# Row normalisation before the PE transposes in the PLE and final norms, replacing the scaled-identity matmuls

A Trainium2 kernel in raw Bass, reviewed for correctness before it was run.

## The reference

~~~python
import jax, jax.numpy as jnp
from jax import lax
import numpy as np
D_MODEL = 1024
BATCH = 1
SEQ = 512
DEPTH = 1
PLE_DIM = 256
ATTN_HEADS = 8
ATTN_HEAD_DIM = 64
ATTN_WIDTH = ATTN_HEADS * ATTN_HEAD_DIM
Q_BLOCK = 128
CONV_WIDTH = ATTN_WIDTH
CONV_K = 3
N_BRANCH = 2
PEER_HEADS = 8
PEER_NKEYS = 128
PEER_N_EXPERTS = PEER_NKEYS * PEER_NKEYS
PEER_QDIM = 256
PEER_HALF = PEER_QDIM // 2
PEER_TOPK = 16
TOKEN_CHUNK = 128
EPS = 1e-6
IN_SIZES = [ATTN_WIDTH, ATTN_WIDTH, ATTN_WIDTH, ATTN_HEADS,
            CONV_WIDTH, CONV_WIDTH, CONV_WIDTH, D_MODEL, D_MODEL]
IN_TOTAL = sum(IN_SIZES)
IN_SPLITS = np.cumsum(IN_SIZES)[:-1].tolist()
kernel_name = "fox_shortconv_peer_hybrid"
def rmsnorm(x, g):
    xf = x.astype(jnp.float32)
    y = xf * lax.rsqrt(jnp.mean(xf * xf, axis=-1, keepdims=True) + EPS) * g.astype(jnp.float32)
    return y.astype(x.dtype)
def forgetting_attention(q, k, v, f_logit):
    B, S, H, Dh = q.shape
    nb = S // Q_BLOCK
    log_f = jax.nn.log_sigmoid(f_logit.astype(jnp.float32))
    c = jnp.cumsum(log_f, axis=1).transpose(0, 2, 1)
    qb = q.reshape(B, nb, Q_BLOCK, H, Dh).transpose(1, 0, 3, 2, 4)
    cqb = c.reshape(B, H, nb, Q_BLOCK).transpose(2, 0, 1, 3)
    kt = k.transpose(0, 2, 1, 3)
    vt = v.transpose(0, 2, 1, 3)
    k_pos = jnp.arange(S)
    scale = ATTN_HEAD_DIM ** -0.5
    def block(args):
        qi, cqi, i = args
        logits = (jnp.einsum('bhqd,bhkd->bhqk', qi, kt).astype(jnp.float32) * scale
                  + cqi[..., :, None] - c[:, :, None, :])
        q_pos = i * Q_BLOCK + jnp.arange(Q_BLOCK)
        mask = k_pos[None, :] <= q_pos[:, None]
        logits = jnp.where(mask, logits, -jnp.inf)
        w = jax.nn.softmax(logits, axis=-1)
        return jnp.einsum('bhqk,bhkd->bhqd', w.astype(vt.dtype), vt)
    out = lax.map(block, (qb, cqb, jnp.arange(nb)))
    return out.transpose(1, 0, 3, 2, 4).reshape(B, S, H * Dh)
def causal_depthwise_conv(z, w):
    C = z.shape[-1]
    return lax.conv_general_dilated(
        z, w[:, None, :].astype(z.dtype), window_strides=(1,),
        padding=[(CONV_K - 1, 0)], dimension_numbers=('NWC', 'WIO', 'NWC'),
        feature_group_count=C)
def peer(h, w_q, k1, k2, u, v):
    B, S, D = h.shape
    q = jnp.einsum('bsd,dhe->bshe', h, w_q)
    s1 = jnp.einsum('bshe,hne->bshn', q[..., :PEER_HALF], k1).astype(jnp.float32)
    s2 = jnp.einsum('bshe,hne->bshn', q[..., PEER_HALF:], k2).astype(jnp.float32)
    v1, i1 = lax.top_k(s1, PEER_TOPK)
    v2, i2 = lax.top_k(s2, PEER_TOPK)
    cand_s = (v1[..., :, None] + v2[..., None, :]).reshape(B, S, PEER_HEADS, PEER_TOPK * PEER_TOPK)
    cand_i = (i1[..., :, None] * PEER_NKEYS + i2[..., None, :]).reshape(B, S, PEER_HEADS, PEER_TOPK * PEER_TOPK)
    top_s, top_j = lax.top_k(cand_s, PEER_TOPK)
    ids = jnp.take_along_axis(cand_i, top_j, axis=-1)
    gates = jax.nn.softmax(top_s, axis=-1)
    T = B * S
    nc = T // TOKEN_CHUNK
    hf = h.reshape(nc, TOKEN_CHUNK, D)
    idf = ids.reshape(nc, TOKEN_CHUNK, PEER_HEADS, PEER_TOPK)
    gf = gates.reshape(nc, TOKEN_CHUNK, PEER_HEADS, PEER_TOPK)
    def chunk(args):
        hc, ic, gc = args
        u_sel = u[ic]
        act = jax.nn.gelu(jnp.einsum('td,thkd->thk', hc, u_sel), approximate=False)
        wgt = gc.astype(hc.dtype) * act
        return jnp.einsum('thk,thkd->td', wgt, v[ic])
    return lax.map(chunk, (hf, idf, gf)).reshape(B, S, D)
def setup_inputs(seed: int = 0) -> dict:
    key = jax.random.key(seed)
    ks = jax.random.split(key, 20)
    D = D_MODEL
    f32 = jnp.float32
    nrm = lambda k, shape, s: jax.random.normal(k, shape, f32) * s
    return {
        "x": nrm(ks[0], (BATCH, SEQ, D), 1.0),
        "p": nrm(ks[1], (DEPTH, BATCH, SEQ, PLE_DIM), 1.0),
        "g_mix": 1.0 + nrm(ks[2], (DEPTH, D), 0.02),
        "w_in": nrm(ks[3], (DEPTH, D, IN_TOTAL), D ** -0.5),
        "b_f": jax.random.uniform(ks[4], (DEPTH, ATTN_HEADS), f32, 1.0, 6.0),
        "conv_w": nrm(ks[5], (DEPTH, CONV_K, CONV_WIDTH), CONV_K ** -0.5),
        "w_branch": nrm(ks[6], (DEPTH, N_BRANCH, ATTN_WIDTH, D), ATTN_WIDTH ** -0.5),
        "w_out": nrm(ks[7], (DEPTH, D, D), D ** -0.5),
        "g_ffn": 1.0 + nrm(ks[8], (DEPTH, D), 0.02),
        "w_peer_q": nrm(ks[9], (DEPTH, D, PEER_HEADS, PEER_QDIM), D ** -0.5),
        "peer_k1": nrm(ks[10], (DEPTH, PEER_HEADS, PEER_NKEYS, PEER_HALF), PEER_HALF ** -0.5),
        "peer_k2": nrm(ks[11], (DEPTH, PEER_HEADS, PEER_NKEYS, PEER_HALF), PEER_HALF ** -0.5),
        "peer_u": nrm(ks[12], (DEPTH, PEER_N_EXPERTS, D), D ** -0.5),
        "peer_v": nrm(ks[13], (DEPTH, PEER_N_EXPERTS, D), PEER_HEADS ** -0.5),
        "g_ple": 1.0 + nrm(ks[14], (DEPTH, D), 0.02),
        "w_ple_gate": nrm(ks[15], (DEPTH, D, D), D ** -0.5),
        "w_ple_proj": nrm(ks[16], (DEPTH, PLE_DIM, D), PLE_DIM ** -0.5),
        "g_final": 1.0 + nrm(ks[17], (D,), 0.02),
    }
def reference(x, p, g_mix, w_in, b_f, conv_w, w_branch, w_out, g_ffn, w_peer_q,
              peer_k1, peer_k2, peer_u, peer_v, g_ple, w_ple_gate, w_ple_proj, g_final):
    B, S, D = x.shape
    for i in range(DEPTH):
        h = rmsnorm(x, g_mix[i])
        proj = h @ w_in[i]
        q, k, v, f_logit, gb, gc_in, xc, g_attn, g_conv = jnp.split(proj, IN_SPLITS, axis=-1)
        attn = forgetting_attention(
            q.reshape(B, S, ATTN_HEADS, ATTN_HEAD_DIM),
            k.reshape(B, S, ATTN_HEADS, ATTN_HEAD_DIM),
            v.reshape(B, S, ATTN_HEADS, ATTN_HEAD_DIM),
            f_logit + b_f[i])
        conv = gb * causal_depthwise_conv(gc_in * xc, conv_w[i])
        branches = jnp.stack([attn, conv], axis=0)
        y_br = jnp.einsum('nbsc,ncd->nbsd', branches, w_branch[i])
        gates = jax.nn.sigmoid(jnp.stack([g_attn, g_conv], axis=0))
        merged = jnp.sum(gates * y_br, axis=0)
        x = x + merged @ w_out[i]
        x = x + peer(rmsnorm(x, g_ffn[i]), w_peer_q[i], peer_k1[i], peer_k2[i], peer_u[i], peer_v[i])
        ple_gate = jax.nn.sigmoid(rmsnorm(x, g_ple[i]) @ w_ple_gate[i])
        x = x + ple_gate * (p[i] @ w_ple_proj[i])
    return rmsnorm(x, g_final)
_drawn_inputs = setup_inputs
def setup_inputs(seed=0):
    import zlib
    import numpy as np
    out = dict(_drawn_inputs(seed))
    spreads = {}
    factors = {'g_ple': 42.925, 'g_final': 8.249}
    for name, (base, spread) in spreads.items():
        noise = np.random.default_rng([zlib.crc32(name.encode()), seed]).standard_normal(out[name].shape)
        drawn = base * np.exp(spread * noise) if base else spread * noise
        out[name] = __import__('jax').numpy.asarray(drawn.astype(out[name].dtype))
    for name, factor in factors.items():
        out[name] = (out[name] * factor).astype(out[name].dtype)
    return out
~~~

## The kernel before

This version passed the check below.

Parts that the change does not touch are left out, as marked.

~~~python
from contextlib import ExitStack
import concourse.bass as bass
from concourse import mybir
F32 = mybir.dt.float32
F32R = mybir.dt.float32r
BF16 = mybir.dt.bfloat16
U32 = mybir.dt.uint32
ALU = mybir.AluOpType
ACT = mybir.ActivationFunctionType
AX = mybir.AxisListType
P = 128
T = 512
TT = T // P
D = 1024
DC = D // P
HEADS = 8
PAIRS = HEADS // 2
HD = 64
CW = 512
CC = CW // P
TAPS = 3
PH = 8
NK = 128
TOPK = 16
HK = PH * TOPK
EPS = 1e-6
MASKED = -3.0e38
UW = 1024
U_V = 0
U_MIX = U_V + 4
N_MIX = 5 * PAIRS
U_MERGE = U_MIX + N_MIX
N_MERGE = 3 * DC
U_OUT = U_MERGE + N_MERGE
U_PQ = U_OUT + DC
N_PQ = 2 * PH
U_DENSE = U_PQ + N_PQ
GB = 8
GROUPS = NK // GB
EARLY = GROUPS - 1
DENSE = T - P
GATE_BUFS = 2
SC = 1
SCORE_BUFS = 6
LOW_LAG = 1
ROUTE_U = 32
TAIL_U = 18
LAST = 4
RING = 8
TILE_ORDER = (1, 2, 3, 0)
BATCH = 16
BATCHES = HK // BATCH
ROWS = 8
ROW_LAG = 5
U_V0 = U_DENSE + NK
U_PLE = U_DENSE + 2 * NK
U_GATE = U_PLE + 3
N_UNITS = U_GATE + DC
END_ORDER = (1, 2, 0, 3)
RAW = 4
SL = 8
MIX = ["q", "k"]
for _i in range(PAIRS):
    MIX += ["C", "x"] + (["q", "k"] if _i < PAIRS - 1 else []) + ["B"]
PAIR_CHUNKS = [36, 36, 40, 32]
AHEAD = 6
# ... lines 67 to 72 left out
GT = 32
CH = T // GT
QUAD = 4
QUADS = DENSE // QUAD
CHUNKS = DENSE // GT
HOTS = 4
HOTS = 4
# ... lines 80 to 95 left out
EXP_AT = (7, 13, 18, 23)
CHOSEN_AT = (9, 15, 21)
def peer_block_kernel(nc, xT, pT, stream, w_f, b_f, conv_w, gains, keysT, gate_dram, gelu_dram, outT):
    ctx = ExitStack()
    with ctx:
        def sb(name, shape, dt, where=ctx):
            return where.enter_context(nc.sbuf_tensor(name, shape, dt))
        score_dram = nc.dram_tensor("score_dram", (NK, P, T), F32, kind="Internal").ap()
        def sem(name):
            return ctx.enter_context(nc.semaphore(name))
# ... lines 106 to 193 left out
        rank = sb("rank", [P, 2, HK], U32, rs)
        rankb = sb("rankb", [P, 2, HK], BF16, rs)
        onehot = sb("onehot", [P, HK, TOPK], BF16, rs)
        gsum = sb("gsum", [P, 2, PH], F32, rs)
        chosen = sb("chosen", [P, 2, 3, HK], F32, rs)
        rs.close()
        gs = ExitStack()
        hot2 = sb("hot2", [P, HOTS, QUAD, NK], F32R, gs)
        hot1 = sb("hot1", [P, HOTS, QUAD, 2, NK], F32R, gs)
        stage = sb("stage", [P, 2, NK, GT], F32, gs)
        gs.close()
        rt.close()
        ex = ExitStack()
        gate = sb("gate", [P, GATE_BUFS, CHUNKS, GB, GT], F32, ex)
        score_in = sb("score_in", [P, SCORE_BUFS, SC, DENSE], F32, ex)
        act_h = sb("act_h", [P, RING, DENSE], F32R, ex)
        act_l = sb("act_l", [P, RING, DENSE], F32R, ex)
        sparse_sum = sb("sparse_sum", [P, D], F32, ex)
        scaled = sb("scaled", [P, TT, P], F32, ex)
        ex.close()
        pl = ExitStack()
        hf2 = sb("hf2", [P, 2, T], F32, pl)
        sg = sb("sg", [P, 2, T], F32, pl)
        upd = sb("upd", [P, 2, T], F32, pl)
        emb1 = sb("emb1", [P, TT, T], F32, pl)
        squares = sb("squares", [P, D], F32, pl)
        outb = sb("outb", [P, 4, T], F32, pl)
        pl.close()
        emb = [gout, emb1]
        xt = [sparse_sum[:]] + [x[:, 2 * t:2 * t + 2, :].rearrange("p a t -> p (a t)") for t in range(1, TT)]
        pairs = [ctx.enter_context(nc.psum_tensor(f"pair{b}", [P, D], F32)) for b in range(4)]
        psum = [pairs[b // 2][:, b % 2 * T:(b % 2 + 1) * T] for b in range(8)]
        x_in = [sem(f"x_in{i}") for i in range(4)]
        const_in = sem("const_in")
        keys_in = sem("keys_in")
        raw_in = [sem(f"raw_in{i}") for i in range(RAW)]
        hi_done = sem("hi_done")
        lo_done = sem("lo_done")
        unit_used = sem("unit_used")
        consts = sem("consts")
        consts2 = sem("consts2")
        sq_ready = sem("sq_ready")
        sq_used = sem("sq_used")
        sum_ready = sem("sum_ready")
        std_ready = sem("std_ready")
        diag_ready = sem("diag_ready")
        row_ready = sem("row_ready")
        hf_ready = sem("hf_ready")
# ... lines 242 to 282 left out
        quad_done = sem("quad_done")
        quad_out = sem("quad_out")
        stage_out = [sem(f"stage_out{i}") for i in range(2)]
        score_kept = [sem(f"score_kept{i}") for i in range(4)]
        early_done = sem("early_done")
        low_own = sem("low_own")
        picks_in = [sem(f"picks_in{i}") for i in range(BATCHES)]
        rows_in = [sem(f"rows_in{i}") for i in range(ROWS)]
        pick_ready = sem("pick_ready")
        pick_gelu = sem("pick_gelu")
        pick_weight = sem("pick_weight")
        row_added = sem("row_added")
        x_turned = sem("x_turned")
        sum_copied = sem("sum_copied")
        v_done = sem("v_done")
        x_copied = sem("x_copied")
        squared2 = sem("squared2")
        std2_ready = sem("std2_ready")
        diag2_ready = sem("diag2_ready")
        turned2 = sem("turned2")
        hf2_ready = sem("hf2_ready")
        hh2_ready = sem("hh2_ready")
        hl2_ready = sem("hl2_ready")
        emb_ready = sem("emb_ready")
        emb_out = sem("emb_out")
        gate_ready = sem("gate_ready")
        sg_ready = sem("sg_ready")
        upd_ready = sem("upd_ready")
        x3_ready = sem("x3_ready")
        squared3 = sem("squared3")
        bias_ready = sem("bias_ready")
        std3_ready = sem("std3_ready")
        diag3_ready = sem("diag3_ready")
        turned3 = sem("turned3")
        score_back = [sem(f"score_back{i}") for i in range(SCORE_BUFS)]
        gate_in = [sem(f"gate_in{i}") for i in range(GATE_BUFS)]
        gelu_done = sem("gelu_done")
        wcopy = sem("wcopy")
        rows_ready = sem("rows_ready")
        wf_split = sem("wf_split")
        w_done = sem("w_done")
        wsplit = sem("wsplit")
        out_ready = sem("out_ready")
        stored = [sem(f"stored{i}") for i in range(4)]
        dve_own = sem("dve_own")
        block = ctx.enter_context(nc.Block())
        def by_act(m):
            return sum(k in "qkC" for k in MIX[:m])
        def by_dve(m):
            return sum(k in "xB" for k in MIX[:m])
        def wait_mix_out(eng, m):
# ... lines 334 to 337 left out
        def wait_low(eng, n):
            if low_by_dve(n):
                eng.wait_ge(low_own, lows_before(n + 1, True))
            else:
                eng.wait_ge(lo_done, lows_before(n + 1, False))
        @block.sync
        def _(sp):
# ... lines 345 to 362 left out
            for n in range(N_UNITS):
# ... lines 364 to 376 left out
                elif n >= U_GATE:
# ... lines 378 to 380 left out
                    sp.dma_start(raw[:, n % RAW, :].rearrange("p (j w) -> p j w", j=4),
                                 part.rearrange("j p w -> p j w")).then_inc(raw_in[n % RAW], 16)
                else:
                    sp.dma_start(raw[:, n % RAW, :], stream[n]).then_inc(raw_in[n % RAW], 16)
# ... lines 385 to 393 left out
        def _(pool):
            nc.gpsimd.memset(mean_w[:], 1.0 / D).then_inc(consts, 1)
            nc.gpsimd.memset(ones[:], 1.0).then_inc(consts, 1)
            nc.gpsimd.memset(eps[:], EPS).then_inc(consts, 1)
            nc.gpsimd.memset(ident[:], 0.0).then_inc(consts, 1)
            nc.gpsimd.memset(tri[:], 1.0).then_inc(consts, 1)
            nc.gpsimd.memset(mask[:], 0.0).then_inc(consts, 1)
# ... lines 401 to 407 left out
            nc.gpsimd.iota(iota_nk[:], pattern=[[1, NK]], base=0, channel_multiplier=0,
                           allow_small_or_imprecise_dtypes=True).then_inc(consts2, 1)
            nc.gpsimd.iota(iota_k[:], pattern=[[1, TOPK]], base=0, channel_multiplier=0,
                           allow_small_or_imprecise_dtypes=True).then_inc(consts2, 1)
            nc.gpsimd.iota(token[:], pattern=[[0, 1]], base=0, channel_multiplier=1,
                           allow_small_or_imprecise_dtypes=True).then_inc(consts2, 1)
            def low(n):
                if low_by_dve(n):
# ... lines 416 to 419 left out
            def low_gates(q):
                pool.wait_ge(high_ready, q + 1)
                equal = hot1[:, q % HOTS, :, 1, :]
                nc.gpsimd.tensor_tensor(equal, equal.bitcast(F32), gT_l[:, QUAD * q:QUAD * (q + 1)].bitcast(F32).unsqueeze(2)
                                        .to_broadcast([P, QUAD, NK]), ALU.mult).then_inc(hot_ready, 1)
            for n in range(U_DENSE + ROUTE_U + SL):
                if n == U_DENSE + ROUTE_U + SL - 2:
# ... lines 427 to 460 left out
        def _(pe):
# ... lines 462 to 544 left out
            for pair in range(PAIRS):
                for s in range(2 * TT):
# ... lines 547 to 558 left out
                    nc.tensor.matmul(psum[3 + g % 2][:, 0:(qi + 1) * P], qa[rows(e), pair % 2, e, qi * P:(qi + 1) * P],
                                     ka[rows(e), pair % 2, e, 0:(qi + 1) * P], start=True, stop=True).then_inc(logits_ready, 1)
                    if g >= 2:
                        transposes(g - 2)
# ... lines 563 to 628 left out
            def chosen_transposed(r):
                tt = TILE_ORDER[r]
                for k in range(3):
                    pe.wait_ge(chosen_ready, 3 * r + k + 1)
                    nc.tensor.transpose(psum[4 + k][:, tt * P:(tt + 1) * P], chosen[:, r % 2, k, :], ident[:]).then_inc(chT_ready, 1)
            pe.wait_ge(sc_out, N_PQ)
            for u in range(ROUTE_U):
# ... lines 636 to 671 left out
                    pe.wait_ge(sum_copied, 1)
                    turn_x(2, 2)
            def block_values(b, tile):
                at = slice((tile - 1) * P, tile * P)
                for half in range(2):
                    cols = slice(half * T, (half + 1) * T)
                    last = three(pairs[tile][:, cols], act_h[:, b % RING, at], act_l[:, b % RING, at],
                                 wh[:, (U_V0 + b) % SL, cols], wl[:, (U_V0 + b) % SL, cols], False, b == NK - 1)
                return last
            for b in range(NK - LAST):
                wait_low(pe, U_V0 + b)
                pe.wait_ge(wsplit, b + 1)
                for tile in range(1, TT):
                    if b == 0 and tile == TT - 1:
                        pe.wait_ge(wsplit, RING)
                        turn_x(tile, tile)
                    last = block_values(b, tile)
                last.then_inc(unit_used, 1)
            def turn_scaled(tile, pair, done):
                for c in range(DC):
                    last = nc.tensor.matmul(pairs[pair][:, c * P:(c + 1) * P], xt[tile][:, c * P:(c + 1) * P], scaled[:, tile, :],
                                            start=True, stop=True)
                    if c % 4 == 3:
                        last.then_inc(done, 1)
            def turn2(i):
                tile = END_ORDER[i]
                pe.wait_ge(diag2_ready, tile + 1)
                if i >= 2:
                    pe.wait_ge(hf2_ready, 2 * (i - 1))
                elif i == 0:
                    pe.wait_ge(wsplit, NK)
                turn_scaled(tile, i % 2, turned2)
            for tile in range(1, TT):
                for b in range(NK - LAST, NK):
                    if tile == 1:
                        wait_low(pe, U_V0 + b)
                        pe.wait_ge(wsplit, b + 1)
                    last = block_values(b, tile)
                    if tile == TT - 1:
                        last.then_inc(unit_used, 1)
                    elif b == NK - 1:
                        last.then_inc(v_done, 1)
                if tile > 1:
                    pe.wait_ge(x_copied, tile - 1)
                    turn2(tile - 2)
            pe.wait_ge(row_added, HK)
            turn2(2)
            def weights(part, n, parts, k, order):
                return part[:, n % SL, :].rearrange(order, j=4, k=parts)[:, k]
            def embedding(half, tile):
# ... lines 722 to 739 left out
                    turn2(3)
            def ple_gate(half, i):
                tile, step = END_ORDER[i], TT * half + i
                cols = slice(tile * P, (tile + 1) * P)
                if half == 0:
                    pe.wait_ge(hl2_ready, 2 * (i + 1))
                if step >= 2:
                    pe.wait_ge(sg_ready, step - 1)
                bank = psum[6 + step % 2].rearrange("p (j w) -> p j w", j=4)
                for c in range(DC):
                    n = U_GATE + 4 * half + c // 2
                    if i == 0 and c % 2 == 0:
                        wait_low(pe, n)
                    last = three(bank, hh[:, c, cols], hl[:, c, cols],
                                 weights(wh, n, 2, c % 2, "p (j k w) -> p k j w"), weights(wl, n, 2, c % 2, "p (j k w) -> p k j w"),
                                 c == 0, c == DC - 1)
                last.then_inc(gate_ready, 1)
            def turn3(i):
                pe.wait_ge(diag3_ready, i + 1)
                if i >= 2:
                    pe.wait_ge(out_ready, 2 * (i - 1))
                turn_scaled(END_ORDER[i], i % 2, turned3)
            for half in range(2):
                for i in range(TT):
                    ple_gate(half, i)
                    if half == 1 and i == 2:
                        turn3(0)
                        turn3(1)
            turn3(2)
            turn3(3)
        @block.scalar
        def _(act):
            for dst, src in ((gain, gains), (wf, w_f), (bfb, b_f), (convw, conv_w)):
                act.dma_start(dst[:], src).then_inc(const_in, 16)
            def high(n):
                act.wait_ge(raw_in[n % RAW], 16 * (n // RAW + 1))
                nc.scalar.activation(wh[:, n % SL, :], raw[:, n % RAW, :], ACT.Copy).then_inc(hi_done, 1)
            def next_high(n):
                if n + SL < N_UNITS:
                    act.wait_ge(unit_used, n + 1)
# ... lines 780 to 787 left out
            def norm(k, hfb, highs=()):
                root(k)
                for c in range(DC):
                    act.wait_ge(hf_ready, DC * k + c + 1)
                    nc.scalar.activation(hh[:, c, :], hfb[:, c % 2, :], ACT.Copy).then_inc(hh_ready, 1)
                    for after, n in highs:
                        if after == c:
# ... lines 795 to 809 left out
            act.wait_ge(f_ready, 1)
            nc.scalar.activation(f_row[:], psum[4][0:HEADS, :], ACT.Copy).then_inc(f_out, 1)
            act.wait_ge(f_abs, 1)
            nc.scalar.activation(fe[:], fa[:], ACT.Exp, scale=-1.0).then_inc(f_exp, 1)
            act.wait_ge(f_exp, 1)
            nc.scalar.activation(fa[:], fe[:], ACT.Ln, bias=ones[:, 0:1]).then_inc(f_ln, 1)
# ... lines 816 to 824 left out
            def mix_out(m):
# ... lines 826 to 828 left out
                if kind == "C":
                    if pair >= 1:
                        act.wait_ge(mix_dve, 2 * pair - 1)
                    nc.scalar.activation(c_in, psum[m % 3][:], ACT.Copy).then_inc(mix_act, 1)
                    return
                dst = qa if kind == "q" else ka
# ... lines 835 to 849 left out
            def probs_out(g):
# ... lines 851 to 853 left out
                qi = g % TT
                nc.scalar.activation(probsT[:, 0:(qi + 1) * P], psum[5][:, 0:(qi + 1) * P], ACT.Copy).then_inc(pT_out, 1)
            for pair in range(PAIRS):
                for s in range(2 * TT):
# ... lines 858 to 890 left out
            for c in range(DC):
# ... lines 892 to 895 left out
                act.wait_ge(mg_out, c + 1)
                nc.scalar.activation(hh[:, c, :], merged[:, c, :], ACT.Copy).then_inc(mh_ready, 1)
            act.dma_start(keys[:], keysT).then_inc(keys_in, 16)
            for c in range(DC):
# ... lines 900 to 905 left out
            def score_out(n):
# ... lines 907 to 909 left out
                nc.scalar.activation(scores[:, n % 2], psum[2 + n % 2][:].rearrange("p (t n) -> p t n", t=TT),
                                     ACT.Copy).then_inc(sc_out, 1)
            for n in range(N_PQ):
                act.wait_ge(unit_used, U_PQ + n + 1)
                if n >= 2:
                    act.wait_ge(sc_ready, n - 1)
                nc.scalar.activation(qT[:, n % 2, :], psum[n % 2][:], ACT.Copy).then_inc(pq_out, 1)
                next_high(U_PQ + n)
                if n >= 1:
                    score_out(n - 1)
            score_out(N_PQ - 1)
            def scores_out(u):
                act.wait_ge(unit_used, U_DENSE + u + 1)
                if u >= 4:
                    act.wait_ge(score_kept[u % 4], 16 * (u // 4))
                nc.scalar.activation(gout[:, u % 4, :], psum[u % 2][:], ACT.Copy).then_inc(early_done, 1)
                next_high(U_DENSE + u)
                act.wait_ge(early_done, u + 1)
                act.dma_start(score_dram[u], gout[:, u % 4, :]).then_inc(score_kept[u % 4], 16)
            for u in range(ROUTE_U):
# ... lines 930 to 934 left out
                if u == CHOSEN_AT[-1] + 1:
                    act.wait_ge(chT_ready, 3 * (TT - 1))
                    for dst, bank in ((i1T, 4), (i2T, 5), (gT, 6), (gT_h, 6)):
                        nc.scalar.activation(dst[:], psum[bank][:, P:], ACT.Copy).then_inc(chT_out, 1)
            for q in range(QUADS):
                chunk, k = divmod(q, GT // QUAD)
# ... lines 941 to 968 left out
            def high_act(b):
# ... lines 970 to 972 left out
                if b >= RING:
                    act.wait_ge(unit_used, U_V0 + b - RING + 1)
                nc.scalar.activation(act_h[:, b % RING, :], act_bank(b), ACT.Copy).then_inc(wcopy, 1)
            for u in range(NK - TAIL_U, NK):
                scores_out(u)
                if u == NK - TAIL_U + 2:
                    act.wait_ge(x_turned, 1)
                    for par in range(2):
                        act.wait_ge(stage_out[par], 16 * (CHUNKS // 2))
                    nc.scalar.activation(sparse_sum[:], pairs[2][:], ACT.Copy).then_inc(sum_copied, 1)
                step = u - NK
                if step >= -RING:
# ... lines 985 to 989 left out
            for step in range(NK):
                high_act(step + RING)
                gelu(step + RING + 2)
                for batch in batch_at(step):
                    act.wait_ge(picks_in[batch], 16 * BATCH)
                    part = slice(BATCH * batch, BATCH * (batch + 1))
                    nc.scalar.activation(picked[:, part], picked[:, part], ACT.Gelu).then_inc(pick_gelu, 1)
                if step < NK - RING:
                    next_high(U_V0 + step)
            def std_of(tile):
                if tile == 0:
                    act.wait_ge(row_added, HK)
                else:
                    act.wait_ge(x_copied, tile)
                    act.wait_ge(squared2, tile)
                nc.scalar.activation(squares[:], xt[tile], ACT.Square, accum_out=ssq2[:, tile:tile + 1]).then_inc(squared2, 1)
                act.wait_ge(squared2, tile + 1)
                nc.scalar.activation(std2[:, tile:tile + 1], ssq2[:, tile:tile + 1], ACT.Sqrt, bias=eps[:],
                                     scale=1.0 / D).then_inc(std2_ready, 1)
            def high2(i):
                cols = slice(END_ORDER[i] * P, (END_ORDER[i] + 1) * P)
                for half in range(2):
                    act.wait_ge(hf2_ready, 2 * i + half + 1)
                    nc.scalar.activation(hh[:, 4 * half:4 * (half + 1), cols],
                                         hf2[:, half, :].rearrange("p (c t) -> p c t", c=4), ACT.Copy).then_inc(hh2_ready, 1)
            def embeddings(half):
                for tile in range(TT):
                    i = TT * half + tile
                    act.wait_ge(emb_ready, i + 1)
                    nc.scalar.activation(emb[half][:, tile, :], psum[4 + i % 2], ACT.Copy).then_inc(emb_out, 1)
            std_of(0)
            for n in range(U_PLE - SL, U_PLE - LAST):
                next_high(n)
            std_of(1)
            std_of(2)
            high2(0)
            for n in range(U_PLE - LAST, U_PLE):
                next_high(n)
            std_of(3)
            high2(1)
            embeddings(0)
            high2(2)
            embeddings(1)
            high2(3)
            act.wait_ge(emb_ready, 2 * TT)
            for n in range(U_PLE, U_GATE):
                high(n + SL)
            def std3_of(i):
                act.wait_ge(squared3, TT + i + 1)
                nc.scalar.activation(std3[:, i:i + 1], ssq3[:, 1, i:i + 1], ACT.Sqrt, bias=bias3[:, i:i + 1],
                                     scale=1.0 / D).then_inc(std3_ready, 1)
            for step in range(2 * TT):
                half, i = divmod(step, TT)
                nc.scalar.activation(spare[:, step:step + 1], eps[:], ACT.Sigmoid)
                act.wait_ge(gate_ready, step + 1)
                if step >= 2:
                    act.wait_ge(upd_ready, step - 1)
                nc.scalar.activation(sg[:, step % 2, :], psum[6 + step % 2], ACT.Sigmoid).then_inc(sg_ready, 1)
                if step == 2 * TT - 1:
                    nc.scalar.activation(spare[:, 2 * TT:], eps[:], ACT.Sqrt)
                act.wait_ge(x3_ready, step + 1)
                if step >= 1:
                    act.wait_ge(squared3, step)
                nc.scalar.activation(squares[:, 0:T], xt[END_ORDER[i]][:, half * T:(half + 1) * T], ACT.Square,
                                     accum_out=ssq3[:, half, i:i + 1]).then_inc(squared3, 1)
                if step == TT + 1:
                    act.wait_ge(bias_ready, 1)
                    std3_of(0)
                    std3_of(1)
                elif step > TT + 1:
                    std3_of(i)
        @block.vector
        def _(dve):
            chain = [0]
            def mark(ins):
                chain[0] += 1
                ins.then_inc(dve_own, 1)
            def link(ins):
                mark(ins)
                dve.wait_ge(dve_own, chain[0])
            def add_square(k, sqb, c):
                dve.wait_ge(sq_ready, DC * k + c + 1)
                if c == 0:
                    nc.vector.tensor_copy(rstd[:], sqb[:, 0, :]).then_inc(sq_used, 1)
                else:
                    dve.wait_ge(sq_used, DC * k + c)
                    nc.vector.tensor_tensor(rstd[:], rstd[:], sqb[:, c % 2, :], ALU.add).then_inc(sq_used, 1)
            def norm(k, hfb):
                dve.wait_ge(std_ready, k + 1)
                link(nc.vector.reciprocal(factor[:], factor[:]))
                for tt in range(TT):
                    nc.vector.tensor_scalar(rstd[:, tt * P:(tt + 1) * P], ident[:], factor[:, tt:tt + 1], None,
                                            ALU.mult).then_inc(diag_ready, 1)
                dve.wait_ge(row_ready, k + 1)
                if k == 3:
                    for c in range(DC):
                        nc.vector.scalar_tensor_tensor(out=outb[:, c, :], in0=x[:, c, :], scalar=gain[:, k, c:c + 1],
                                                       in1=psum[7][:], op0=ALU.mult, op1=ALU.mult).then_inc(out_ready, 1)
                    return
                for c in range(DC + 1):
                    if c < DC:
                        if c >= 2:
                            dve.wait_ge(h_ready, DC * k + c - 1)
                        nc.vector.scalar_tensor_tensor(out=hfb[:, c % 2, :], in0=x[:, c, :], scalar=gain[:, k, c:c + 1],
                                                       in1=psum[7][:], op0=ALU.mult, op1=ALU.mult).then_inc(hf_ready, 1)
                    if c >= 1:
                        dve.wait_ge(hf_ready, DC * k + c)
# ... lines 1097 to 1123 left out
            nc.vector.tensor_copy(cum[:], psum[5][0:HEADS, :]).then_inc(cum_out, 1)
            nc.vector.tensor_scalar(ncum[:], psum[5][0:HEADS, :], -1.0, None, ALU.mult).then_inc(cum_out, 1)
            def mix_out(m):
                kind, pair = MIX[m], (m - 2) // 5
                dve.wait_ge(unit_used, U_MIX + m + 1)
                if kind == "x":
                    dve.wait_ge(mix_act, by_act(m))
                    nc.vector.tensor_tensor(z[:, TAPS - 1:], psum[m % 3][:], c_in, ALU.mult).then_inc(mix_dve, 1)
                    dve.wait_ge(mix_dve, by_dve(m) + 1)
                    link(nc.vector.tensor_scalar(cv, z[:, 2:2 + T], convw[:, 2, pair:pair + 1], None, ALU.mult))
# ... lines 1134 to 1136 left out
                    return
                nc.vector.tensor_tensor(cv, psum[m % 3][:], cv, ALU.mult).then_inc(mix_dve, 1)
                dve.wait_ge(mix_dve, by_dve(m) + 1)
                link(nc.vector.tensor_copy(conv_h[:, pair, :], cv))
# ... lines 1141 to 1147 left out
            for pair in range(PAIRS):
                for s in range(2 * TT):
# ... lines 1150 to 1159 left out
                    nc.vector.tensor_reduce(nmax[:, g % 3:g % 3 + 1], bank[:, 0:(qi + 1) * P], AX.X, ALU.max,
                                            negate=True).then_inc(max_ready, 1)
                    dve.wait_ge(exp_done, g + 1)
                    link(nc.vector.reciprocal(rsum[:, g % 3:g % 3 + 1], rsum[:, g % 3:g % 3 + 1]))
                    row = probs[g % 3][:, 0:(qi + 1) * P]
                    nc.vector.tensor_scalar(row, row, rsum[:, g % 3:g % 3 + 1], None, ALU.mult).then_inc(probs_ready, 1)
                    if pair >= 1 and s == 3:
                        pair_done(pair - 1)
# ... lines 1168 to 1189 left out
            norm(1, hf1)
            def best(rows):
                own = [0] * len(rows)
                for step in range(5):
# ... lines 1194 to 1209 left out
            for r, tt in enumerate(TILE_ORDER):
# ... lines 1211 to 1239 left out
                nc.vector.tensor_tensor(chosen[:, r % 2, 2, :].rearrange("p (h k) -> p h k", h=PH), top[:],
                                        gsum[:, 0, :].unsqueeze(2).to_broadcast([P, PH, TOPK]),
                                        ALU.mult).then_inc(chosen_ready, 1)
            mine = chosen[:, (TT - 1) % 2]
            dve.wait_ge(chosen_ready, 3 * TT)
            link(nc.vector.scalar_tensor_tensor(out=picked[:], in0=mine[:, 0, :], scalar=float(NK), in1=mine[:, 1, :],
                                                op0=ALU.mult, op1=ALU.add))
            dve.wait_ge(consts2, 6)
            nc.vector.tensor_scalar(row_at[:], picked[:], float(NK * U_V0), None, ALU.add).then_inc(pick_ready, 1)
            nc.vector.tensor_scalar(score_at[:], picked[:], float(T), token[:, 0:1], ALU.mult, ALU.add).then_inc(pick_ready, 1)
            nc.vector.tensor_copy(pick_g[:], mine[:, 2, :]).then_inc(pick_ready, 1)
            dve.wait_ge(pick_ready, 3)
            dve.wait_ge(chT_out, 4)
            link(nc.vector.tensor_tensor(gT_l[:], gT[:], gT_h[:].bitcast(F32), ALU.subtract))
            def one_hots(q):
# ... lines 1255 to 1262 left out
                nc.vector.tensor_tensor(hot1[:, q % HOTS, :, 0, :], equal.bitcast(F32),
                                        gT_h[:, at].bitcast(F32).unsqueeze(2).to_broadcast([P, QUAD, NK]),
                                        ALU.mult).then_inc(high_ready, 1)
            for q in range(HOTS):
                one_hots(q)
# ... lines 1268 to 1281 left out
            def weigh(b):
# ... lines 1283 to 1288 left out
                bank = act_bank(b).rearrange("p (c t) -> p c t", c=CHUNKS)
                nc.vector.tensor_tensor(bank, bank, gate[:, g % GATE_BUFS, :, j, :], ALU.mult).then_inc(w_done, 1)
            def low_act(b):
                if b >= NK:
# ... lines 1293 to 1300 left out
            def add_row(k):
# ... lines 1302 to 1306 left out
                nc.vector.scalar_tensor_tensor(out=sparse_sum[:], in0=rows[:, k % ROWS, :], scalar=pick_w[:, k:k + 1],
                                               in1=sparse_sum[:], op0=ALU.mult, op1=ALU.add).then_inc(row_added, 1)
            weigh(0)
            for b in range(RING):
                weigh(b + 1)
                low_act(b)
            for step in range(NK):
                weigh(step + RING + 1)
                low_act(step + RING)
                for batch in batch_at(step):
                    dve.wait_ge(pick_gelu, batch + 1)
                    part = slice(BATCH * batch, BATCH * (batch + 1))
                    nc.vector.tensor_tensor(pick_w[:, part], picked[:, part], pick_g[:, part], ALU.mult).then_inc(pick_weight, 1)
                if LOW_LAG <= step < NK - SL + LOW_LAG:
                    low(U_V0 + SL + step - LOW_LAG)
                for k in rows_at(step - ROW_LAG):
                    dve.wait_ge(pick_weight, k // BATCH + 1)
                    add_row(k)
            def copy_x(tile):
                if tile == TT - 1:
                    dve.wait_ge(unit_used, U_PLE)
                else:
                    dve.wait_ge(v_done, tile)
                nc.vector.tensor_copy(xt[tile], pairs[tile][:]).then_inc(x_copied, 1)
            def scale2(tile):
                dve.wait_ge(std2_ready, tile + 1)
                link(nc.vector.reciprocal(std2[:, tile:tile + 1], std2[:, tile:tile + 1]))
                nc.vector.tensor_scalar(scaled[:, tile, :], ident[:], std2[:, tile:tile + 1], None, ALU.mult).then_inc(diag2_ready, 1)
            def gained(bank, k, half):
                return (bank.rearrange("p (c t) -> p c t", c=4),
                        gain[:, k, 4 * half:4 * (half + 1)].unsqueeze(2).to_broadcast([P, 4, P]))
            def split2(i):
                cols = slice(END_ORDER[i] * P, (END_ORDER[i] + 1) * P)
                for half in range(2):
                    dve.wait_ge(turned2, 2 * i + half + 1)
                    if i >= 1:
                        dve.wait_ge(hl2_ready, 2 * (i - 1) + half + 1)
                    bank, g = gained(psum[2 * (i % 2) + half], 2, half)
                    nc.vector.tensor_tensor(hf2[:, half, :].rearrange("p (c t) -> p c t", c=4), bank, g, ALU.mult).then_inc(hf2_ready, 1)
                for half in range(2):
                    dve.wait_ge(hh2_ready, 2 * i + half + 1)
                    high = hh[:, 4 * half:4 * (half + 1), cols].bitcast(F32)
                    nc.vector.tensor_tensor(hl[:, 4 * half:4 * (half + 1), cols], hf2[:, half, :].rearrange("p (c t) -> p c t", c=4),
                                            high, ALU.subtract).then_inc(hl2_ready, 1)
            scale2(0)
            for n in range(U_PLE, U_PLE + LAST):
                low(n)
            copy_x(1)
            scale2(1)
            copy_x(2)
            scale2(2)
            split2(0)
            copy_x(3)
            for n in range(U_PLE + LAST, U_PLE + SL):
                low(n)
            split2(1)
            scale2(3)
            split2(2)
            split2(3)
            for n in range(U_PLE + SL, N_UNITS):
                low(n)
            def scale3(i):
                dve.wait_ge(std3_ready, i + 1)
                link(nc.vector.reciprocal(std3[:, i:i + 1], std3[:, i:i + 1]))
                nc.vector.tensor_scalar(scaled[:, END_ORDER[i], :], ident[:], std3[:, i:i + 1], None, ALU.mult).then_inc(diag3_ready, 1)
            def out(i):
                for half in range(2):
                    k = 2 * i + half
                    dve.wait_ge(turned3, k + 1)
                    if k >= 4:
                        dve.wait_ge(stored[k % 4], 16)
                    bank, g = gained(psum[2 * (i % 2) + half], 3, half)
                    nc.vector.tensor_tensor(outb[:, k % 4, :].rearrange("p (c t) -> p c t", c=4), bank, g, ALU.mult).then_inc(out_ready, 1)
            for step in range(2 * TT):
                half, i = divmod(step, TT)
                tile = END_ORDER[i]
                dve.wait_ge(sg_ready, step + 1)
                dve.wait_ge(emb_out, 2 * TT)
                if step >= 2:
                    dve.wait_ge(x3_ready, step - 1)
                nc.vector.tensor_tensor(upd[:, step % 2, :], sg[:, step % 2, :], emb[half][:, tile, :], ALU.mult).then_inc(upd_ready, 1)
                dve.wait_ge(upd_ready, step + 1)
                part = xt[tile][:, half * T:(half + 1) * T]
                nc.vector.tensor_tensor(part, part, upd[:, step % 2, :], ALU.add).then_inc(x3_ready, 1)
                if step == TT - 1:
                    dve.wait_ge(squared3, TT)
                    nc.vector.tensor_scalar(bias3[:], ssq3[:, 0, :], 1.0 / D, EPS, ALU.mult, ALU.add).then_inc(bias_ready, 1)
                elif step == TT + 1:
                    scale3(0)
# ... lines 1396 to 1434 left out
def kernel(**inputs):
# ... lines 1436 to 1453 left out
    args = {n: nc.dram_tensor(n, v.shape, mybir.dt.from_np(v.dtype), kind="ExternalInput").ap() for n, v in arrays.items()}
    gate_dram = nc.dram_tensor("gate_dram", (CH, P, NK, GT), F32, kind="Internal").ap()
    gelu_dram = nc.dram_tensor("gelu_dram", (GB * EARLY, P, T), F32, kind="Internal").ap()
    outT = nc.dram_tensor("outT", (DC, P, T), F32, kind="ExternalOutput").ap()
# ... lines 1458 to 1461 left out
~~~

## The change

The last two norms used to scale and turn each token tile in one step, as a full fp32 matmul against an identity scaled by the reciprocal deviation. This version scales the token rows first and turns them with plain PE transposes against the constant `ident`. For the PLE norm, VectorE writes the scaled rows to `normed`, two buffers laid over `sg` and `upd`, which are idle then. For the final norm the rows are scaled in place, the first half on VectorE and the second on ScalarE, and the `scaled` buffer goes away.

~~~diff
--- before.py
+++ after.py
@@ -208,9 +208,8 @@
         score_in = sb("score_in", [P, SCORE_BUFS, SC, DENSE], F32, ex)
         act_h = sb("act_h", [P, RING, DENSE], F32R, ex)
         act_l = sb("act_l", [P, RING, DENSE], F32R, ex)
         sparse_sum = sb("sparse_sum", [P, D], F32, ex)
-        scaled = sb("scaled", [P, TT, P], F32, ex)
         ex.close()
         pl = ExitStack()
         hf2 = sb("hf2", [P, 2, T], F32, pl)
         sg = sb("sg", [P, 2, T], F32, pl)
@@ -219,8 +218,9 @@
         squares = sb("squares", [P, D], F32, pl)
         outb = sb("outb", [P, 4, T], F32, pl)
         pl.close()
         emb = [gout, emb1]
+        normed = [sg[:].rearrange("p a t -> p (a t)"), upd[:].rearrange("p a t -> p (a t)")]
         xt = [sparse_sum[:]] + [x[:, 2 * t:2 * t + 2, :].rearrange("p a t -> p (a t)") for t in range(1, TT)]
         pairs = [ctx.enter_context(nc.psum_tensor(f"pair{b}", [P, D], F32)) for b in range(4)]
         psum = [pairs[b // 2][:, b % 2 * T:(b % 2 + 1) * T] for b in range(8)]
         x_in = [sem(f"x_in{i}") for i in range(4)]
@@ -297,9 +297,9 @@
         v_done = sem("v_done")
         x_copied = sem("x_copied")
         squared2 = sem("squared2")
         std2_ready = sem("std2_ready")
-        diag2_ready = sem("diag2_ready")
+        normed2 = sem("normed2")
         turned2 = sem("turned2")
         hf2_ready = sem("hf2_ready")
         hh2_ready = sem("hh2_ready")
         hl2_ready = sem("hl2_ready")
@@ -311,9 +311,10 @@
         x3_ready = sem("x3_ready")
         squared3 = sem("squared3")
         bias_ready = sem("bias_ready")
         std3_ready = sem("std3_ready")
-        diag3_ready = sem("diag3_ready")
+        rstd3_ready = sem("rstd3_ready")
+        normed3 = sem("normed3")
         turned3 = sem("turned3")
         score_back = [sem(f"score_back{i}") for i in range(SCORE_BUFS)]
         gate_in = [sem(f"gate_in{i}") for i in range(GATE_BUFS)]
         gelu_done = sem("gelu_done")
@@ -686,22 +687,20 @@
                         pe.wait_ge(wsplit, RING)
                         turn_x(tile, tile)
                     last = block_values(b, tile)
                 last.then_inc(unit_used, 1)
-            def turn_scaled(tile, pair, done):
+            def turn(rows, pair, done):
                 for c in range(DC):
-                    last = nc.tensor.matmul(pairs[pair][:, c * P:(c + 1) * P], xt[tile][:, c * P:(c + 1) * P], scaled[:, tile, :],
-                                            start=True, stop=True)
+                    last = nc.tensor.transpose(pairs[pair][:, c * P:(c + 1) * P], rows[:, c * P:(c + 1) * P], ident[:])
                     if c % 4 == 3:
                         last.then_inc(done, 1)
             def turn2(i):
-                tile = END_ORDER[i]
-                pe.wait_ge(diag2_ready, tile + 1)
+                pe.wait_ge(normed2, i + 1)
                 if i >= 2:
                     pe.wait_ge(hf2_ready, 2 * (i - 1))
                 elif i == 0:
                     pe.wait_ge(wsplit, NK)
-                turn_scaled(tile, i % 2, turned2)
+                turn(normed[i % 2], i % 2, turned2)
             for tile in range(1, TT):
                 for b in range(NK - LAST, NK):
                     if tile == 1:
                         wait_low(pe, U_V0 + b)
@@ -754,12 +753,12 @@
                                  weights(wh, n, 2, c % 2, "p (j k w) -> p k j w"), weights(wl, n, 2, c % 2, "p (j k w) -> p k j w"),
                                  c == 0, c == DC - 1)
                 last.then_inc(gate_ready, 1)
             def turn3(i):
-                pe.wait_ge(diag3_ready, i + 1)
+                pe.wait_ge(normed3, 2 * (i + 1))
                 if i >= 2:
                     pe.wait_ge(out_ready, 2 * (i - 1))
-                turn_scaled(END_ORDER[i], i % 2, turned3)
+                turn(xt[END_ORDER[i]], i % 2, turned3)
             for half in range(2):
                 for i in range(TT):
                     ple_gate(half, i)
                     if half == 1 and i == 2:
@@ -1037,8 +1036,12 @@
             def std3_of(i):
                 act.wait_ge(squared3, TT + i + 1)
                 nc.scalar.activation(std3[:, i:i + 1], ssq3[:, 1, i:i + 1], ACT.Sqrt, bias=bias3[:, i:i + 1],
                                      scale=1.0 / D).then_inc(std3_ready, 1)
+            def second_half(i):
+                act.wait_ge(rstd3_ready, i + 1)
+                part = xt[END_ORDER[i]][:, T:D]
+                nc.scalar.activation(part, part, ACT.Copy, scale=std3[:, i:i + 1]).then_inc(normed3, 1)
             for step in range(2 * TT):
                 half, i = divmod(step, TT)
                 nc.scalar.activation(spare[:, step:step + 1], eps[:], ACT.Sigmoid)
                 act.wait_ge(gate_ready, step + 1)
@@ -1055,10 +1058,13 @@
                 if step == TT + 1:
                     act.wait_ge(bias_ready, 1)
                     std3_of(0)
                     std3_of(1)
+                    second_half(0)
+                    second_half(1)
                 elif step > TT + 1:
                     std3_of(i)
+                    second_half(i)
         @block.vector
         def _(dve):
             chain = [0]
             def mark(ins):
@@ -1327,12 +1333,15 @@
                     dve.wait_ge(unit_used, U_PLE)
                 else:
                     dve.wait_ge(v_done, tile)
                 nc.vector.tensor_copy(xt[tile], pairs[tile][:]).then_inc(x_copied, 1)
-            def scale2(tile):
+            def scale2(i):
+                tile = END_ORDER[i]
                 dve.wait_ge(std2_ready, tile + 1)
                 link(nc.vector.reciprocal(std2[:, tile:tile + 1], std2[:, tile:tile + 1]))
-                nc.vector.tensor_scalar(scaled[:, tile, :], ident[:], std2[:, tile:tile + 1], None, ALU.mult).then_inc(diag2_ready, 1)
+                if i >= 2:
+                    dve.wait_ge(turned2, 2 * (i - 1))
+                nc.vector.tensor_scalar(normed[i % 2], xt[tile], std2[:, tile:tile + 1], None, ALU.mult).then_inc(normed2, 1)
             def gained(bank, k, half):
                 return (bank.rearrange("p (c t) -> p c t", c=4),
                         gain[:, k, 4 * half:4 * (half + 1)].unsqueeze(2).to_broadcast([P, 4, P]))
             def split2(i):
@@ -1347,16 +1356,16 @@
                     dve.wait_ge(hh2_ready, 2 * i + half + 1)
                     high = hh[:, 4 * half:4 * (half + 1), cols].bitcast(F32)
                     nc.vector.tensor_tensor(hl[:, 4 * half:4 * (half + 1), cols], hf2[:, half, :].rearrange("p (c t) -> p c t", c=4),
                                             high, ALU.subtract).then_inc(hl2_ready, 1)
-            scale2(0)
             for n in range(U_PLE, U_PLE + LAST):
                 low(n)
             copy_x(1)
+            scale2(0)
+            copy_x(2)
             scale2(1)
-            copy_x(2)
+            split2(0)
             scale2(2)
-            split2(0)
             copy_x(3)
             for n in range(U_PLE + LAST, U_PLE + SL):
                 low(n)
             split2(1)
@@ -1366,10 +1375,12 @@
             for n in range(U_PLE + SL, N_UNITS):
                 low(n)
             def scale3(i):
                 dve.wait_ge(std3_ready, i + 1)
-                link(nc.vector.reciprocal(std3[:, i:i + 1], std3[:, i:i + 1]))
-                nc.vector.tensor_scalar(scaled[:, END_ORDER[i], :], ident[:], std3[:, i:i + 1], None, ALU.mult).then_inc(diag3_ready, 1)
+                nc.vector.reciprocal(std3[:, i:i + 1], std3[:, i:i + 1]).then_inc(rstd3_ready, 1)
+                dve.wait_ge(rstd3_ready, i + 1)
+                part = xt[END_ORDER[i]][:, 0:T]
+                nc.vector.tensor_scalar(part, part, std3[:, i:i + 1], None, ALU.mult).then_inc(normed3, 1)
             def out(i):
                 for half in range(2):
                     k = 2 * i + half
                     dve.wait_ge(turned3, k + 1)
~~~

## The check

The check is the build for the chip, then a run in the instruction-level simulator with its race detector on. The run must end, and the outputs must be finite and agree with the reference within bounds. The ways it can end:

A. it passes
B. a data race: two accesses to the same memory (SBUF, PSUM or DRAM) that nothing orders, a PSUM bank conflict among them
C. a semaphore race: a wait that different increments can meet, or an increment or clear that is not ordered with a wait and can change what the wait sees
D. deadlock or hang: instructions wait on each other for ever, whether the build finds the cycle, the simulator stops, or the run times out
E. NaN or inf turns up in an output or on the way
F. wrong values: finite, but they differ from the reference by more than the check allows
G. a read of memory that was never written or still holds another tile's data, or an access out of bounds
H. the build refuses the kernel: no space, an operand or instruction that the hardware rules do not allow, or a check of the builder such as low-precision accumulation
I. the chip stops the program with an error

## The review, before the run

**Final norm, `normed3` (least trusted).** Two engines increment this semaphore. VectorE does so in `scale3(i)` (call it Di) and ScalarE in `second_half(i)` (Ai). PE waits `pe.wait_ge(normed3, 2 * (i + 1))`, a bare count that must stand for "Di and Ai".
- At step TT+1 ScalarE runs `std3_of(0)`, `std3_of(1)`, `second_half(0)`, `second_half(1)`. Both `std3_ready` increments therefore come before A0.
- VectorE can do D0, see `std3_ready` at 2, take the second reciprocal and do D1 without waiting for A0. The only link between A0 and VectorE runs the other way, through `rstd3_ready`.
- `turn3(0)` waits for 2. {D0, A0} meets it, and so does {D0, D1}. In the second case PE transposes `xt[1][:, T:D]` while ScalarE may still be rewriting it.
- Nothing else on PE orders A0. Before `turn3(0)` the last related wait is `sg_ready >= 5` in `ple_gate(1, 2)`, and A0 comes after the sixth sigmoid.
- By rough cost, two 512-column fp32 VectorE multiplies plus a small reciprocal take about as long as one 512-column ScalarE copy with a pointer scale. Timing does not separate them either.

Later waits are sound. D2 needs `std3_ready` 3, which ScalarE issues after A0 and A1, so a count of 4 means D0, D1, A0, A1. The same holds for 6 and 8. Only `turn3(0)` is ambiguous, because two tiles are released together there. Elsewhere the kernel keeps one semaphore per engine (`mix_act`/`mix_dve`, `lo_done`/`low_own`).

**In-place scaling otherwise.** `std3_of` waits `squared3 >= TT+i+1`, so the squares have read both halves. `std3_ready` then protects VectorE's write of the first half. The in-place reciprocal is covered by `rstd3_ready` on both engines.

**`normed` over `sg`/`upd`.** These lie at 4–12 KiB of the shared region, inside gate buffer 0 (12 KiB). That buffer was last read by VectorE's `weigh`, whose results VectorE consumes before this point. Gate group 15 uses the other buffer.
- Reuse: `scale2(2)` waits `turned2 >= 2` and `scale2(3)` waits `turned2 >= 4`, so PE has finished with each buffer.
- The first sigmoid into `sg` follows `high2(2)` and `high2(3)`. Those wait for `hf2_ready`, which follows `turned2`. The first write of `upd` follows `split2(3)`. Safe.

**PLE counts.** VectorE alone increments `normed2`, in the order i = 0..3, and `turn2(i)` waits i+1. `scale2(0)` handles tile 1 after `copy_x(1)`, and `std2_ready >= 2` follows `x_copied >= 1`. `scale2(2)` reads `sparse_sum` after ScalarE saw `row_added` at HK. Safe.

**Deadlock.** In the PLE part, `copy_x(1)`, `scale2(0)`, `turn2(0)`, `split2(0)`, `scale2(2)`, `copy_x(3)` form no cycle, since PE reaches `v_done` 2 before it waits for `normed2`. The new ScalarE wait in `second_half(1)` needs `scale3(1)` before VectorE's next wait for `sg_ready`. That call is in lines not shown; it probably follows `scale3(0)` directly. If it came a step later, the two engines would block each other.

**Operands.** Fp32 transposes against `ident` into PSUM already appear for `chosen`. Each output is 128 columns inside one bank. The Trainium skill's "ScalarE: Activation LUTs" allows a per-partition scale pointer, and Copy is in every table set. Input and output APs coincide exactly, so VectorE's two-port mode cannot overrun its own source.

**Numerics.** Scaling a row and then transposing gives the same product as the diagonal matmul. The gain is still applied afterwards.

Chances: A 0.10, B 0.15, C 0.61, D 0.07, E 0.01, F 0.02, G 0.01, H 0.02, I 0.01.

Forecast: C

## The result

The version failed with a semaphore race.

~~~text
SemaphoreRace: PE (I-11842) waits for semaphore $215 normed3 >= 2, which can be met by DVE (I-19108) (incremented it to 1), Activation (I-15258) (incremented it to 2) and also by DVE (I-19108) (incremented it to 1), Activation (I-15258) (incremented it to 2), Activation (I-15260) (incremented it to 4): on hardware the wait may pass after either.
~~~

## The repair

A later version passed the same check. Against the failing version:

~~~diff
--- before.py
+++ after.py
@@ -307,19 +307,20 @@
         emb_out = sem("emb_out")
         gate_ready = sem("gate_ready")
         sg_ready = sem("sg_ready")
         upd_ready = sem("upd_ready")
         x3_ready = sem("x3_ready")
         squared3 = sem("squared3")
         bias_ready = sem("bias_ready")
         std3_ready = sem("std3_ready")
         rstd3_ready = sem("rstd3_ready")
-        normed3 = sem("normed3")
+        left3 = sem("left3")
+        right3 = sem("right3")
         turned3 = sem("turned3")
         score_back = [sem(f"score_back{i}") for i in range(SCORE_BUFS)]
         gate_in = [sem(f"gate_in{i}") for i in range(GATE_BUFS)]
         gelu_done = sem("gelu_done")
         wcopy = sem("wcopy")
         rows_ready = sem("rows_ready")
         wf_split = sem("wf_split")
         w_done = sem("w_done")
         wsplit = sem("wsplit")
@@ -748,19 +749,20 @@
                 for c in range(DC):
                     n = U_GATE + 4 * half + c // 2
                     if i == 0 and c % 2 == 0:
                         wait_low(pe, n)
                     last = three(bank, hh[:, c, cols], hl[:, c, cols],
                                  weights(wh, n, 2, c % 2, "p (j k w) -> p k j w"), weights(wl, n, 2, c % 2, "p (j k w) -> p k j w"),
                                  c == 0, c == DC - 1)
                 last.then_inc(gate_ready, 1)
             def turn3(i):
-                pe.wait_ge(normed3, 2 * (i + 1))
+                pe.wait_ge(left3, i + 1)
+                pe.wait_ge(right3, i + 1)
                 if i >= 2:
                     pe.wait_ge(out_ready, 2 * (i - 1))
                 turn(xt[END_ORDER[i]], i % 2, turned3)
             for half in range(2):
                 for i in range(TT):
                     ple_gate(half, i)
                     if half == 1 and i == 2:
                         turn3(0)
                         turn3(1)
@@ -1034,19 +1036,19 @@
             for n in range(U_PLE, U_GATE):
                 high(n + SL)
             def std3_of(i):
                 act.wait_ge(squared3, TT + i + 1)
                 nc.scalar.activation(std3[:, i:i + 1], ssq3[:, 1, i:i + 1], ACT.Sqrt, bias=bias3[:, i:i + 1],
                                      scale=1.0 / D).then_inc(std3_ready, 1)
             def second_half(i):
                 act.wait_ge(rstd3_ready, i + 1)
                 part = xt[END_ORDER[i]][:, T:D]
-                nc.scalar.activation(part, part, ACT.Copy, scale=std3[:, i:i + 1]).then_inc(normed3, 1)
+                nc.scalar.activation(part, part, ACT.Copy, scale=std3[:, i:i + 1]).then_inc(right3, 1)
             for step in range(2 * TT):
                 half, i = divmod(step, TT)
                 nc.scalar.activation(spare[:, step:step + 1], eps[:], ACT.Sigmoid)
                 act.wait_ge(gate_ready, step + 1)
                 if step >= 2:
                     act.wait_ge(upd_ready, step - 1)
                 nc.scalar.activation(sg[:, step % 2, :], psum[6 + step % 2], ACT.Sigmoid).then_inc(sg_ready, 1)
                 if step == 2 * TT - 1:
                     nc.scalar.activation(spare[:, 2 * TT:], eps[:], ACT.Sqrt)
@@ -1373,19 +1375,19 @@
             split2(2)
             split2(3)
             for n in range(U_PLE + SL, N_UNITS):
                 low(n)
             def scale3(i):
                 dve.wait_ge(std3_ready, i + 1)
                 nc.vector.reciprocal(std3[:, i:i + 1], std3[:, i:i + 1]).then_inc(rstd3_ready, 1)
                 dve.wait_ge(rstd3_ready, i + 1)
                 part = xt[END_ORDER[i]][:, 0:T]
-                nc.vector.tensor_scalar(part, part, std3[:, i:i + 1], None, ALU.mult).then_inc(normed3, 1)
+                nc.vector.tensor_scalar(part, part, std3[:, i:i + 1], None, ALU.mult).then_inc(left3, 1)
             def out(i):
                 for half in range(2):
                     k = 2 * i + half
                     dve.wait_ge(turned3, k + 1)
                     if k >= 4:
                         dve.wait_ge(stored[k % 4], 16)
                     bank, g = gained(psum[2 * (i % 2) + half], 3, half)
                     nc.vector.tensor_tensor(outb[:, k % 4, :].rearrange("p (c t) -> p c t", c=4), bank, g, ALU.mult).then_inc(out_ready, 1)
             for step in range(2 * TT):
~~~

## Why

**The fault.** Two engines count into `normed3`, and one wait reads their sum as if it said which engine had counted. VectorE adds one per `scale3(i)`, after scaling columns `0:T` (call it Di). ScalarE adds one per `second_half(i)`, after scaling columns `T:D` (Ai). PE runs `pe.wait_ge(normed3, 2 * (i + 1))`. For `turn3(0)` that is 2, meant as D0 and A0.

**Why 2 does not mean that.** At step TT+1 ScalarE issues, in this order:

- `std3_of(0)`
- `std3_of(1)`
- `second_half(0)`
- `second_half(1)`

Both `std3_ready` increments therefore precede A0. VectorE's `scale3(1)` waits only for `std3_ready` and for its own `rstd3_ready`, so no shown line of it makes D1 wait for A0. D0 and D1 also sum to 2. PE has no other wait that covers A0: `ple_gate(1, 2)` waits for `sg_ready` 5, while A0 follows the sixth sigmoid.

**The message, counted out.**

- I-19108 makes the first increment of all. It is VectorE's, so it is D0.
- I-15258 makes the second. It is ScalarE's first, so it is A0.
- I-15260 brings the count to 4. The third increment is not named.
- A2 needs a third `rstd3_ready`, which VectorE issues after D1. With each engine completing in order, the third increment is D1 and I-15260 is A1.

The first set is {D0, A0}. The second adds A1, which no shown line places after PE's wait. The message does not print {D0, D1}. That set follows from the code, and it is the harmful one, because with it PE could transpose `xt[1][:, T:D]` without A0 having finished. How the checker builds its second set is not shown.

The message also limits what the left-out lines can hold. If `scale3(1)` stood behind something that needs `turn3(0)`, A1 would be ordered after the wait.

The later waits are not named. D2 needs a third `std3_ready`, which ScalarE issues after A1. A count of 4 can therefore only be D0, D1, A0 and A1. The same argument holds for 6 and 8.

**The repair.** Every changed line belongs to the cure.

- `left3` is incremented only by VectorE and `right3` only by ScalarE.
- `pe.wait_ge(left3, i + 1)` and `pe.wait_ge(right3, i + 1)` each count one in-order engine. The values 1 and 1 can only mean D0 and A0.

This adds the ordering of PE behind A0 that was missing, so it does more than quiet the check. The waits on `rstd3_ready` and the transposes are unchanged in it. So are `normed2` and the buffers laid over `sg` and `upd`. None of these was the cause of this failure, and the later version passed with the repair in.

**Not settled.** The failing run does not show wrong data. In that run A0 was the second increment, ahead of D1. Whether D1 ever overtakes A0 was not run.

## On a chip

It could do harm: if D1 overtakes A0, PE can transpose tile 1's columns `T:D` while they are unscaled or half rewritten, and the output can then be wrong with nothing in the code to report it. The missing order rests on the code, and the Trainium skill's "Trainium Architecture — The Big Picture" calls unsynchronised access by independent engines a real hazard. Whether chip timing ever brings about that order is not shown.

## The review in hindsight

The review named the fault, the semaphore, the wait and the letter. The deciding step was to ask which increments can sum to 2 and not only whether there are enough: "{D0, A0} meets it, and so does {D0, D1}." It then looked for another PE wait behind A0 and found that `sg_ready >= 5` comes too early. It also showed why 4, 6 and 8 are sound, and the message names only the wait for 2.

The review's alternative set is not the one the tool printed. The tool lists D0, A0 and A1. The review did not remark that A1 is unordered against the wait as well, though `second_half(1)` itself waits only for `rstd3_ready`, which points to it.

"Timing does not separate them either" was a rough estimate. In the run A0 counted before D1. The conclusion did not need timing, since no wait ordered the two.

The doubt about a deadlock at `second_half(1)` was fairly left open. The message closes it for that place, since I-15260 did increment.

## What to carry to other kernels

When one step is split over two engines and both increment one semaphore, list every set of increments that can reach each waited value. With increments of one each, as here, a sum short of all the increments says which ones are in only if something else keeps every later increment behind those it is meant to count. Look hardest where two trips are released together, as `std3_of(0)` and `std3_of(1)` were here. One semaphore per producing engine, with a wait on each, passed the check here.
